# A change to a kernel

A Trainium2 kernel in Tile. Each change is traced through the code before it is run; then its result is given, and at the end why.

## The inputs

From the reference program:

~~~python
D_MODEL = 1024
BATCH = 1
SEQ = 2048
DEPTH = 1
MIX_WIDTH = D_MODEL
ATT_WIDTH = MIX_WIDTH // 2
POOL_WIDTH = MIX_WIDTH - ATT_WIDTH
HEAD_DIM = 64
N_Q_HEADS = ATT_WIDTH // HEAD_DIM
N_KV_HEADS = 2
Q_PER_KV = N_Q_HEADS // N_KV_HEADS
KV_WIDTH = N_KV_HEADS * HEAD_DIM
Q_BLOCK = 128
GRID_W = 64
AXIS_ROPE_DIM = HEAD_DIM // 2
ROPE_THETA = 10000.0
POOL_WINDOWS = (2, 4, 8, 16)
N_POOL_GROUPS = len(POOL_WINDOWS)
POOL_GROUP_DIM = POOL_WIDTH // N_POOL_GROUPS
IN_PROJ_WIDTH = ATT_WIDTH + 2 * KV_WIDTH + POOL_WIDTH
D_FF = 2816
CONV_W = 3
N_MOD = 6
EPS = 1e-6
kernel_name = "hybrid_gqa_pool_convffn_adaln_block"
_drawn_inputs = setup_inputs
def setup_inputs(seed: int = 0) -> dict:
    key = jax.random.key(seed)
    ks = jax.random.split(key, 16)
    f32 = jnp.float32
    nrm = lambda k, shape, s: jax.random.normal(k, shape, f32) * s
    return {
        "x": nrm(ks[0], (BATCH, SEQ, D_MODEL), 1.0),
        "c": nrm(ks[1], (BATCH, D_MODEL), 1.0),
        "w_ada": nrm(ks[2], (DEPTH, D_MODEL, N_MOD * D_MODEL), 0.5 * D_MODEL ** -0.5),
        "b_ada": nrm(ks[3], (DEPTH, N_MOD * D_MODEL), 0.01),
        "norm1_g": 1.0 + nrm(ks[4], (DEPTH, D_MODEL), 0.02),
        "w_in": nrm(ks[5], (DEPTH, D_MODEL, IN_PROJ_WIDTH), D_MODEL ** -0.5),
        "q_norm_g": 1.0 + nrm(ks[6], (DEPTH, HEAD_DIM), 0.02),
        "k_norm_g": 1.0 + nrm(ks[7], (DEPTH, HEAD_DIM), 0.02),
        "w_pool": nrm(ks[8], (DEPTH, N_POOL_GROUPS, POOL_GROUP_DIM, POOL_GROUP_DIM), POOL_GROUP_DIM ** -0.5),
        "pool_scale": 1.0 + nrm(ks[9], (DEPTH, POOL_WIDTH), 0.1),
        "w_out": nrm(ks[10], (DEPTH, MIX_WIDTH, D_MODEL), MIX_WIDTH ** -0.5),
        "norm2_g": 1.0 + nrm(ks[11], (DEPTH, D_MODEL), 0.02),
        "w_up": nrm(ks[12], (DEPTH, D_MODEL, 2 * D_FF), D_MODEL ** -0.5),
        "conv_w": nrm(ks[13], (DEPTH, CONV_W, 2 * D_FF), CONV_W ** -0.5),
        "conv_b": nrm(ks[14], (DEPTH, 2 * D_FF), 0.01),
        "w_down": nrm(ks[15], (DEPTH, D_FF, D_MODEL), D_FF ** -0.5),
    }
def setup_inputs(seed=0):
    import zlib
    import numpy as np
    out = dict(_drawn_inputs(seed))
    spreads = {}
    factors = {'b_ada': 5.252,
     'norm1_g': 8.0,
     'q_norm_g': 8.0,
     'k_norm_g': 8.0,
     'pool_scale': 2.97,
     'norm2_g': 8.0,
     'conv_b': 34.441}
    for name, (base, spread) in spreads.items():
        noise = np.random.default_rng([zlib.crc32(name.encode()), seed]).standard_normal(out[name].shape)
        drawn = base * np.exp(spread * noise) if base else spread * noise
        out[name] = __import__('jax').numpy.asarray(drawn.astype(out[name].dtype))
    for name, factor in factors.items():
        out[name] = (out[name] * factor).astype(out[name].dtype)
    return out
~~~

## The kernel

This version passes the check below. Parts that the changes do not touch are left out, as marked.

~~~python
from contextlib import ExitStack
import numpy as np
import concourse.bass as bass
import concourse.tile as tile
from concourse import mybir
from concourse.masks import make_identity
from concourse._compat import with_exitstack
F32 = mybir.dt.float32
F32R = mybir.dt.float32r
BF16 = mybir.dt.bfloat16
AF = mybir.ActivationFunctionType
ALU = mybir.AluOpType
AX = mybir.AxisListType
PSUM = bass.MemoryType.PSUM
P = 128
T = 2048
D = 1024
KD = D // P
NH = 8
HD = 64
NKV = 2
NG = 4
D_FF = 2816
NF = D_FF // P
EPS = 1e-6
BT = 256
NB = T // BT
QC = 512
NC = T // QC
NKT = T // P
HT = 1024
SL = 342
def step(gen, n=1):
    for _ in range(n):
        try:
            next(gen)
        except StopIteration:
            return False
    return True
def drain(gen):
    for _ in gen:
        pass
@with_exitstack
def hybrid_block(ctx: ExitStack, tc: tile.TileContext, x, c, w_ada, b_ada, norm1_g, w_in,
# ... lines 45 to 47 left out
    V, S, G, PE, SP = nc.vector, nc.scalar, nc.gpsimd, nc.tensor, nc.sync
# ... lines 49 to 54 left out
    def rows(v):
        return v.rearrange("(a p) -> a p", p=P)
# ... lines 57 to 60 left out
    g_scr = tc.dram_tile([P, D], F32, name="g_scr")
    wo_scr = tc.dram_tile([2, D, D], F32, name="wo_scr")
    x1_scr = tc.dram_tile([T, D], F32, name="x1_scr")
    h2_scr = tc.dram_tile([KD, P, T], F32, name="h2_scr")
    r_scr = tc.dram_tile([NH * NC, 2, 1, QC], F32, name="r_scr")
    const = ctx.enter_context(tc.tile_pool(name="const", bufs=1))
    ident = const.tile([P, P], F32, name="ident")
    make_identity(nc, ident)
    identr = const.tile([P, P], F32R, name="identr")
    V.tensor_copy(out=identr, in_=ident)
    ones = const.tile([P, P], F32, name="ones")
    G.memset(ones, 1.0)
    onesz = const.tile([P, 192], F32, name="onesz")
    G.memset(onesz, 0.0)
    G.memset(onesz[:, 64:128], 1.0)
    onesr = const.tile([P, 192], F32R, name="onesr")
    V.tensor_copy(out=onesr, in_=onesz)
    mhalf = const.tile([P, 16], F32, name="mhalf")
    G.memset(mhalf, -0.5)
    cols = const.tile([P, 256], F32, name="cols")
    mod_c = const.tile([P, 4, KD], F32, name="mod_c")
    CC, CB, CN1, CN2, CPS, CCB, CW = 0, 8, 56, 64, 72, 76, 128
    def wcol(tap, j):
        n = tap * 44 + j
        return cols[:, CW + n:CW + n + 1] if n < 128 else cols[:, 120 + n - 128:121 + n - 128]
    def rstd_of(pool, ss, n, inv):
        r = pool.tile([P, n], F32, tag=f"rstd{n}", name="rstd", bufs=2)
        G.tensor_scalar(out=r, in0=ss, scalar1=inv, scalar2=EPS, op0=ALU.mult, op1=ALU.add)
        G.tensor_tensor(out=r, in0=r, in1=mhalf[:, 0:n], op=ALU.pow)
        return r
    with tc.tile_pool(name="p1", bufs=1) as p1, \
            tc.tile_pool(name="ps1", bufs=1, space=PSUM) as ps1:
        wi_hi, wi_lo = ([p1.tile([P, KD, n], F32R, name=f"wi_{nm}{n}") for n in (768, 512)]
                        for nm in ("hi", "lo"))
        def wcols(w, c0, n):
            return w[0][:, :, c0:c0 + n] if c0 < 768 else w[1][:, :, c0 - 768:c0 - 768 + n]
        rows_c = p1.tile([P, 2, BT], F32, tag="hf", name="rows_c", bufs=2)[0:8, 0, 0:P]
        SP.dma_start(out=rows_c, in_=rows(c[0]))
        tpc = ps1.tile([P, 512], F32, tag="tp", name="tpcc", bufs=2)
        PE.transpose(out=tpc[:, 0:8], in_=rows_c, identity=ident[0:8, 0:8])
        cact = const.tile([P, KD], F32, name="cact")
        S.activation(out=cact, in_=tpc[:, 0:8], func=AF.Silu)
        rows_a = p1.tile([P, P], F32, tag="rows", name="rows_a", bufs=2)
        G.memset(rows_a, 0.0)
        SP.dma_start(out=rows_a[8:56], in_=rows(b_ada))
        SP.dma_start(out=rows_a[56:64], in_=rows(norm1_g))
        SP.dma_start(out=rows_a[64:72], in_=rows(norm2_g))
        SP.dma_start(out=rows_a[72:76], in_=rows(pool_scale))
        SP.dma_start(out=rows_a[76:120], in_=rows(conv_b))
        cw = conv_w.rearrange("w (a p) -> (w a) p", p=P)
        SP.dma_start(out=rows_a[120:124], in_=cw[128:132])
        rows_b = p1.tile([P, P], F32, tag="rows", name="rows_b", bufs=2)
        SP.dma_start(out=rows_b, in_=cw[0:128])
        tp = ps1.tile([P, 512], F32, tag="tp", name="tpc", bufs=2)
        PE.transpose(out=tp[:, 0:128], in_=rows_a, identity=ident)
        PE.transpose(out=tp[:, 128:256], in_=rows_b, identity=ident)
        V.tensor_copy(out=cols, in_=tp[:, 0:256])
        g10 = p1.tile([P, 10, HD], F32, name="g10")
        qkrow = p1.tile([P, P], F32, tag="rows", name="qkrow", bufs=2)[0:1, :]
        SP.dma_start(out=qkrow[:, 0:64], in_=q_norm_g.unsqueeze(0))
        SP.dma_start(out=qkrow[:, 64:128], in_=k_norm_g.unsqueeze(0))
        gq = ps1.tile([P, 512], F32, tag="tp", name="gq", bufs=2)
# ... lines 123 to 125 left out
        def big(tag):
            t = p1.tile([P, KD, BT], F32R, tag=tag, name=f"big_{tag}", bufs=2).bitcast(F32)
            t = t.rearrange("p k t -> p (k t)")
            return [t[:, 0:D], t[:, D:2 * D]]
        def small(tag, shape, dtype=F32R, bufs=1):
            t = p1.tile(shape, dtype, tag=tag, name=f"small_{tag}", bufs=bufs)
            if dtype is F32R:
                t = t.bitcast(F32)
            if len(shape) == 3:
                t = t.rearrange("p a b -> p (a b)")
            elif len(shape) == 4:
                t = t.rearrange("p a b c -> p (a b c)")
            return t[:, 0:D]
        BG = V
        def gen_acc(sec, acc, stage, ahead=2, eng=V):
            was = []
            def load(k):
                if k < KD:
                    was.append(stage())
                    SP.dma_start(out=was[k], in_=w_ada[k * P:(k + 1) * P, sec * D:(sec + 1) * D])
# ... lines 146 to 157 left out
        def mod_col(sec, slot, acc):
            ps = ps1.tile([P, 512], F32, tag="pu", name=f"mc{sec}", bufs=2)
            for j in range(KD):
                PE.matmul(ps[:, j:j + 1], acc[:, j * P:(j + 1) * P], ones[:, 0:1], start=True, stop=True)
            tc.keep_in_program_order(
                V.tensor_tensor(out=mod_c[:, slot], in0=ps[:, 0:KD],
                                in1=cols[:, CB + 8 * sec:CB + 8 * sec + 8], op=ALU.add))
        def mod_scale(slot, cn):
            V.scalar_tensor_tensor(out=mod_c[:, slot], in0=mod_c[:, slot], scalar=1.0,
                                   in1=cols[:, cn:cn + 8], op0=ALU.add, op1=ALU.mult)
        def new_acc(sec):
            return p1.tile([P, D], F32, tag="macc", name=f"macc{sec}", bufs=1)
        def stage():
            return p1.tile([P, D], F32, tag="stage", name="stage", bufs=2)
        def gen_col(sec, slot, cn=None):
            acc = new_acc(sec)
            yield from gen_acc(sec, acc, stage, eng=BG)
            for _ in range(4):
                yield
            mod_col(sec, slot, acc)
            if cn is not None:
                mod_scale(slot, cn)
            yield
        def gen_row(sec, slot):
# ... lines 182 to 187 left out
            for n in range(2):
                ps = ps1.tile([P, 512], F32, tag="pu", name=f"mr{sec}_{n}", bufs=2)
# ... lines 190 to 198 left out
            for i, k in enumerate(ks):
# ... lines 200 to 206 left out
                wh = p1.tile([P, D], F32R, tag="woh", name=f"woh{k}", bufs=1)
# ... lines 208 to 213 left out
        def gen_h(b):
            xns = []
            for t in range(2):
                tok = b * BT + t * P
                xt = p1.tile([P, D], F32, tag="xt", name=f"xt{tok}", bufs=3)
                SP.dma_start(out=xt, in_=x[tok:tok + P])
                junk = p1.tile([P, D], BF16, tag="junk", name=f"junk{tok}", bufs=1)
                ss = p1.tile([P, 1], F32, tag="ss", name=f"ss{tok}", bufs=2)
# ... lines 222 to 226 left out
            h_hi = p1.tile([P, KD, BT], F32R, tag="h_hi", name=f"h_hi{b}", bufs=2)
            h_lo = p1.tile([P, KD, BT], F32R, tag="h_lo", name=f"h_lo{b}", bufs=2)
            hts[b] = (h_hi, h_lo)
            for kp in range(KD // 2):
                tp = ps1.tile([P, 2, BT], F32, tag="tp", name=f"tp{b}_{kp}", bufs=2)
                hf = p1.tile([P, 2, BT], F32, tag="hf", name=f"hf{b}_{kp}", bufs=2)
# ... lines 233 to 250 left out
        def stage_a():
            it[0] += 1
            return bufs_a[(it[0] - 1) % len(bufs_a)]
# ... lines 254 to 272 left out
        wp_hi = p1.tile([P, NG, P], F32R, name="wp_hi")
        wp_lo = p1.tile([P, NG, P], F32R, name="wp_lo")
        wps = stage()[:, 0:NG * P].rearrange("p (g d) -> p g d", g=NG)
        SP.dma_start(out=wps, in_=w_pool.rearrange("g c d -> c g d"))
        S.copy(out=wp_hi, in_=wps)
        V.tensor_tensor(out=wp_lo, in0=wps, in1=wp_hi.bitcast(F32), op=ALU.subtract)
        edge = p1.tile([P, NG, 16], F32, name="edge")
# ... lines 280 to 287 left out
        UW = BT + 24
        RB = 0
        prev_u = [None] * NG
        def gen_u(b, us):
            h_hi, h_lo = hts[b]
            last = b == NB - 1
            for g in range(NG):
                u = p1.tile([P, UW], F32, tag=f"u{g}", name=f"u{b}_{g}", bufs=2 + g // 2)
# ... lines 296 to 301 left out
                ps = ps1.tile([P, 512], F32, tag="pu", name=f"pu{b}_{g}", bufs=2)
# ... lines 303 to 312 left out
        def gen_qkv(b, t, chains):
# ... lines 314 to 316 left out
            pa = ps1.tile([P, 512], F32, tag="pq", name=f"pa{tok}", bufs=3)
            pb = ps1.tile([P, 512], F32, tag="pq", name=f"pb{tok}", bufs=3)
# ... lines 319 to 325 left out
            raw = p1.tile([P, 10, HD], F32, tag="raw", name=f"raw{tok}", bufs=2)
# ... lines 327 to 329 left out
            vst = p1.tile([P, NKV, P], F32R, tag="vst", name=f"vst{tok}", bufs=2)
# ... lines 331 to 337 left out
            cs_t = p1.tile([P, 2, HD], F32, tag="rope", name=f"rope{tok}", bufs=2)
            SP.dma_start(out=cs_t, in_=rope[tok:tok + P])
            chains.append((b, tok, raw, cs_t))
        def gen_rope(b, tok, raw, cs_t, res):
            E = V if b >= RB else G
            t1 = p1.tile([P, 10, HD], F32, tag="t1", name=f"t1{tok}", bufs=1)
# ... lines 344 to 346 left out
            ss = p1.tile([P, 10], F32, tag="ss10", name=f"ss10{tok}", bufs=2)
# ... lines 348 to 365 left out
            khl = p1.tile([P, NKV, 4, HD], F32R, tag="khl", name=f"khl{tok}", bufs=1)
# ... lines 367 to 372 left out
            qhl = p1.tile([P, NH, 2, HD], F32R, tag="qhl", name=f"qhl{tok}", bufs=1)
# ... lines 374 to 378 left out
        def gen_tr(tok, qhl, khl):
            for _ in range(4):
                yield
            tr = ps1.tile([P, 4, P], F32R, tag="tr", name=f"trk{tok}", bufs=1)
# ... lines 383 to 388 left out
            kst = p1.tile([P, 2 * NKV, P], F32, tag="kst", name=f"kst{tok}", bufs=1)
# ... lines 390 to 393 left out
            else:
                qst = p1.tile([P, NH, P], F32, tag="qst", name=f"qst{tok}", bufs=1)
            for hb in range(2):
                tr = ps1.tile([P, 4, P], F32R, tag="tr", name=f"tr{tok}_{hb}", bufs=1)
# ... lines 398 to 403 left out
        def windows(b, us):
            last = b == NB - 1
            nout = BT + (8 if last else 0)
            L = 16 + BT + (8 if last else 0)
            res = []
            for g in range(NG):
# ... lines 410 to 412 left out
                for lev in range(g + 1):
                    sh = 1 << lev
                    dst = p1.tile([P, UW], F32, tag=f"win{lev % 2}", name=f"win{b}_{g}_{lev}", bufs=1)
# ... lines 416 to 418 left out
                pf = p1.tile([P, 264], F32, tag="pf", name=f"pf{b}_{g}", bufs=1)
# ... lines 420 to 431 left out
                ph = p1.tile([P, 264], F32R, tag="ph", name=f"ph{b}_{g}", bufs=2)
                pl = p1.tile([P, 264], F32R, tag="pl", name=f"pl{b}_{g}", bufs=2)
# ... lines 434 to 438 left out
        def gen_mix(b, us):
            nout = BT + (8 if b == NB - 1 else 0)
            t0 = b * BT
            mst = [p1.tile([P, NG, 264], F32R, tag=f"mst{i}", name=f"mst{b}_{i}", bufs=1) for i in range(2)]
# ... lines 443 to 446 left out
            for g in range(NG):
# ... lines 448 to 452 left out
                ps = ps1.tile([P, 512], F32, tag="pu", name=f"pm{b}_{g}", bufs=2)
# ... lines 454 to 464 left out
        def chain(*gens):
            for g in gens:
                yield from g
        late = chain(gen_row(2, 0), gen_col(3, 2), gen_col(4, 3, CN2), gen_row(5, 1))
# ... lines 469 to 519 left out
    with tc.tile_pool(name="po", bufs=1, side="right", reuse_waits="tile") as po, \
            tc.tile_pool(name="ps2", bufs=1, space=PSUM, reuse_waits="tile") as ps2:
        ctx2 = ExitStack()
        ctx4 = ExitStack()
        pw = ctx4.enter_context(tc.tile_pool(name="pw", bufs=1, side="right", reuse_waits="tile"))
        px = ctx2.enter_context(tc.tile_pool(name="px", bufs=1, side="right", reuse_waits="tile"))
        p2 = ctx2.enter_context(tc.tile_pool(name="p2", bufs=1, reuse_waits="tile"))
        kA = p2.tile([P, NKV, T], F32R, name="kA")
        kB = p2.tile([P, NKV, T], F32R, name="kB")
        vt = p2.tile([P, NKT, 5 * HD], F32R, name="vt")
        p2.tile([P, QC], F32, tag="att", name="att_place", bufs=1)
        wo = [[pool.tile([P, 4, D], F32R, name=f"wo{half}_{i}") for i in range(2)]
              for half, pool in ((0, po), (1, pw))]
        def load_kv(a):
            for t0, t1 in ((0, T - BT), (T - BT, T)):
                for i, m in enumerate((kA, kB)):
                    G.dma_start(out=m[:, a, t0:t1], in_=k_scr[i, a, :, t0:t1])
                G.dma_start(out=vt[:, t0 // P:t1 // P, 192 * a:192 * a + P],
                            in_=v_scr[t0:t1, a].rearrange("(n p) d -> p n d", p=P))
        def load_wo(half):
            for i, m in enumerate(wo[half]):
                G.dma_start(out=m, in_=wo_scr[i, half * 4 * P:(half + 1) * 4 * P].rearrange(
                    "(k p) n -> p k n", p=P))
        V.tensor_copy(out=vt[:, :, 128:192], in_=ones[:, 0:64].unsqueeze(1).broadcast_to([P, NKT, 64]))
        units = [(c_, h) for c_ in range(NC) for h in range(NH)]
        NU = len(units)
        qtiles = {}
        def load_q(u):
            if u >= NU:
                return
            c_, h = units[u]
            qa = p2.tile([P, QC], F32R, tag="qa", name=f"qa{u}", bufs=3)
            qb = p2.tile([P, QC], F32R, tag="qb", name=f"qb{u}", bufs=3)
            cs = slice(c_ * QC, (c_ + 1) * QC)
            G.dma_start(out=qa, in_=q_scr[h, :, cs])
            G.dma_start(out=qb[0:64], in_=q_scr[h, 0:64, cs])
            qtiles[u] = (qa, qb)
        def gen_max(u):
# ... lines 558 to 560 left out
            mx = p2.tile([P, 4, 4], F32, tag="mx", name=f"mx{u}", bufs=2)
            for jq in range(16):
                for j, qt in ((jq // 4, jq % 4) if u == 0 else (jq % 4, jq // 4),):
                    ps = ps2.tile([P, 512], F32, tag="mx", name=f"pmx{u}_{qt}_{j}", bufs=2)
                    PE.matmul(ps, qa[:, qt * P:(qt + 1) * P], kA[:, a, j * 512:(j + 1) * 512],
                              start=True, stop=True)
                    V.tensor_reduce(out=mx[:, qt, j:j + 1], in_=ps, axis=AX.X, op=ALU.max)
                    yield
            nm = p2.tile([P, 4], F32R, tag="nm", name=f"nm{u}", bufs=2)
            V.tensor_reduce(out=nm, in_=mx, axis=AX.X, op=ALU.max, negate=True)
            row = ps2.tile([P, 512], F32, tag="mx", name=f"row{u}", bufs=2)
            yield
            for qt in range(4):
                PE.matmul(row[0:1, qt * P:(qt + 1) * P], nm[:, qt:qt + 1], identr, start=True, stop=True)
            S.copy(out=qb[64:65, :], in_=row[0:1, :])
            yield
        att = {}
        open_units = {}
        ONE_PE = 2
        E1, E2 = V, G
        def gen_unit(u):
            c_, h = units[u]
            a = h // 4
            qa, qb = qtiles.pop(u)
            acc = p2.tile([P, QC], F32, tag="acc", name=f"acc{u}", bufs=1)
            A = ps2.tile([P, 512], F32, tag="A", name=f"A{u}", bufs=1)
            B = ps2.tile([P, 512], F32, tag="B", name=f"B{u}", bufs=1)
            o64 = slice(64 * a, 64 * a + P)
            pend = []
            first = []
            def pv(kt, ph, pl):
                PE.matmul(A, vt[:, kt, 192 * a:192 * a + P], ph, start=kt == 0, stop=kt == NKT - 1)
                PE.matmul(B, vt[:, kt, 64 + 64 * a:192 + 64 * a], pl, start=kt == 0, stop=False)
                if kt >= NKT - ONE_PE:
                    PE.matmul(B, onesr[:, o64], ph, start=False, stop=False)
            for kt in range(NKT):
                ks = slice(kt * P, (kt + 1) * P)
                s = ps2.tile([P, 512], F32, tag="S", name=f"S{u}_{kt}", bufs=3)
                PE.matmul(s, kA[:, a, ks], qa, start=True, stop=False)
                PE.matmul(s, kB[0:65, a, ks], qb[0:65], start=False, stop=True)
                ph = p2.tile([P, QC], F32R, tag="ph", name=f"ph{u}_{kt}", bufs=4)
                pl = p2.tile([P, QC], F32R, tag="pl", name=f"pl{u}_{kt}", bufs=3)
                S.activation(out=ph, in_=s, func=AF.Exp, scale=0.125)
                S.activation(out=s, in_=s, func=AF.Exp, scale=0.125)
                V.tensor_tensor(out=pl, in0=s, in1=ph.bitcast(F32), op=ALU.subtract)
                if kt == 1:
                    G.tensor_tensor(out=acc, in0=first[0].bitcast(F32), in1=ph.bitcast(F32), op=ALU.add)
                elif 1 < kt < NKT - ONE_PE:
                    G.tensor_tensor(out=acc, in0=acc, in1=ph.bitcast(F32), op=ALU.add)
                first.append(ph)
                pend.append((kt, ph, pl))
                if len(pend) > 2:
                    pv(*pend.pop(0))
                yield
            while pend:
                pv(*pend.pop(0))
                yield
            PE.matmul(B, onesz[:, o64], acc, start=False, stop=True)
            dr = slice(64 * a, 64 * a + 64)
            rr = slice(64 - 64 * a, 128 - 64 * a)
            r0 = 64 - 64 * a
            o1 = p2.tile([P, QC], F32, tag="o1", name=f"o1{u}", bufs=1)
            rb = p2.tile([P, QC], F32, tag="rb", name=f"rb{u}", bufs=1)
            rc = p2.tile([P, 4], F32, tag="rc", name=f"rc{u}", bufs=2)
            S.copy(out=o1[dr], in_=A[rr])
            S.copy(out=o1[r0:r0 + 1], in_=B[r0:r0 + 1])
            V.tensor_tensor(out=o1[dr], in0=A[dr], in1=o1[dr], op=ALU.add)
            V.tensor_tensor(out=o1[dr], in0=B[dr], in1=o1[dr], op=ALU.add)
            if u == NU - 1:
                V.reciprocal(out=o1[r0:r0 + 1], in_=o1[r0:r0 + 1])
                open_units[u] = (o1, o1[r0:r0 + 1], dr)
                yield
                return
            SP.dma_start(out=r_scr[u, 0], in_=o1[r0:r0 + 1])
            SP.dma_start(out=rc, in_=r_scr[u, 0].rearrange("o (p i) -> (o p) i", i=4))
# ... lines 636 to 640 left out
        def finish(u):
            c_, h = units[u]
            o1, rb, dr = open_units.pop(u)
            if u == NU - 1:
                row, rb = rb, ps2.tile([P, 512], F32, tag="A", name="rb_last", bufs=1)
                PE.matmul(rb, ones[64 - dr.start:65 - dr.start, :], row, start=True, stop=True)
            if h == 0:
                pool = po if c_ % 2 else px
                att[c_] = pool.tile([P, 4, QC], F32R, tag="atth", name=f"atth{c_}", bufs=1), \
                    pool.tile([P, 4, QC], F32R, tag="attl", name=f"attl{c_}", bufs=1)
            if h % 2 == 0:
                att["f"] = p2.tile([P, QC], F32, tag="att", name=f"att{u}", bufs=1)
# ... lines 653 to 655 left out
            E = V if u == NU - 1 else E1
            E.tensor_tensor(out=at[lo:lo + 64], in0=o1[dr], in1=rb[dr], op=ALU.mult)
            if h % 2 == 1:
                S.copy(out=ah[:, h // 2], in_=at)
                E = V if u == NU - 1 else E2
                E.tensor_tensor(out=al[:, h // 2], in0=at, in1=ah[:, h // 2].bitcast(F32),
                                op=ALU.subtract)
        def load_mix(c_):
            cs = slice(c_ * QC, (c_ + 1) * QC)
            src = []
            for i in range(2):
                m = pw.tile([P, NG, QC], F32R, tag=f"mix{i}", name=f"mix{i}_{c_}", bufs=1)
                G.dma_start(out=m, in_=mix_scr[i, :, :, cs].rearrange("g p t -> p g t"))
                src.append(m)
            return src
        def gen_half(ps, src, half, t, n, start, stop):
            (sh, sl), (wh, wl) = src, wo[half]
            ts_, ns = slice(t * P, (t + 1) * P), slice(n * 512, (n + 1) * 512)
            i = 0
            for k in range(4):
                for l_, r_ in ((sh, wh), (sh, wl), (sl, wh)):
                    PE.matmul(ps, l_[:, k, ts_], r_[:, k, ns], start=start and i == 0, stop=stop and i == 11)
                    i += 1
                    yield
        def gen_out(c_, half, wait=0):
# ... lines 681 to 684 left out
            if half == 0:
                src = att.pop(c_)
            for t in range(4):
                tok = c_ * QC + t * P
                for n in range(2):
                    ns = slice(n * 512, (n + 1) * 512)
                    x1 = px.tile([P, 512], F32, tag="x1", name=f"x1{tok}_{n}_{half}", bufs=2)
                    SP.dma_start(out=x1, in_=x[tok:tok + P, ns] if half == 1 else x1_scr[tok:tok + P, ns])
                    ps = ps2.tile([P, 512], F32, tag="misc", name=f"po{tok}_{n}_{half}", bufs=1)
                    yield from gen_half(ps, src, half, t, n, True, True)
                    V.tensor_tensor(out=x1, in0=ps, in1=x1, op=ALU.add)
                    SP.dma_start(out=x1_scr[tok:tok + P, ns], in_=x1)
        def gen_ln2(t, x1, junk, hts, bank, stat, wait):
            tok = t * P
            ss = stat.tile([P, 1], F32, tag="ss2", name=f"ss2{tok}", bufs=2)
            S.activation(out=junk(), in_=x1, func=AF.Square, accum_out=ss)
            r = rstd_of(stat, ss, 1, 1.0 / D)
            for _ in range(wait[0]):
                yield
            V.tensor_scalar(out=x1, in0=x1, scalar1=r, scalar2=None, op0=ALU.mult)
            for _ in range(wait[1]):
                yield
            for q in range(2):
                tp = bank(f"tp2{tok}_{q}")
                for i in range(4):
                    k = q * 4 + i
                    PE.transpose(out=tp[:, i * P:(i + 1) * P], in_=x1[:, k * P:(k + 1) * P], identity=ident)
                    yield
                hv = hts(q)
# ... lines 714 to 717 left out
        def ln2_early(t):
            xt = pw.tile([P, NG, QC], F32R, tag="mix0", name=f"lx{t}", bufs=1)
            ht = pw.tile([P, NG, QC], F32R, tag="mix1", name=f"lh{t}", bufs=1)
            xt = xt.bitcast(F32).rearrange("p g t -> p (g t)")
            ht = ht.bitcast(F32).rearrange("p g t -> p (g t)")
            SP.dma_start(out=xt[:, 0:D], in_=x1_scr[t * P:(t + 1) * P])
            yield from gen_ln2(t, xt[:, 0:D], lambda: xt[:, D:2 * D], lambda q: ht[:, q * 512:(q + 1) * 512],
                               lambda nm: ps2.tile([P, 512], F32, tag="misc", name=nm, bufs=1), p2, LW)
        LW = (4, 4)
        tails = []
        def gen_tail_pool(tags, mix):
            for tag, bufs in tags:
                t, n = divmod(len(tails), 2)
                ps = ps2.tile([P, 512], F32, tag=tag, name=f"pt{t}_{n}", bufs=bufs)
                tails.append(ps)
                yield from gen_half(ps, mix, 1, t, n, True, False)
        mix3 = []
        def gen_first():
            mix3.extend(load_mix(NC - 1))
            for _ in range(12):
                yield
            yield from gen_tail_pool((("misc", 1), ("mx", 2), ("mx", 2)), mix3)
# ... lines 740 to 752 left out
        FU = 1
        rate = 0.0
        for u in range(NU):
            nxt = gen_max(u + 1) if u + 1 < NU else iter(())
            if u % NH == 0 and u or u == FU:
                drain(filler)
                c_ = u // NH
# ... lines 760 to 762 left out
            for _ in gen_unit(u):
                n += 1
                step(nxt)
                frac += rate
                while frac >= 1:
                    step(filler)
                    frac -= 1
                if n == 10 and u > 0:
                    finish(u - 1)
                if n == 2:
# ... lines 773 to 787 left out
        pa = ctx3.enter_context(tc.tile_pool(name="pa", bufs=1, reuse_waits="tile"))
        PARTS = ((0, 640, 322), (640, 768, 386), (1408, 640, 322))
        OPS = ("b11", "t2", "b21", "t3", "t1", "t4", "b22")
        def raw4(name):
            return pa.tile([P, D], F32, tag="raw4", name=name, bufs=4)
        def raw2(name):
            return pa.tile([P, 512], F32, tag="raw2", name=name, bufs=3)
        def gen_ops(p, res):
            o0, no, N = PARTS[p]
            pin = tc.keep_in_program_order if p else (lambda i: i)
            t = {}
            for nm in OPS:
                t[nm] = tuple(pa.tile([P, 4, 386], F32R, tag=f"{nm}{i}", name=f"{nm}{i}_{p}", bufs=1)
# ... lines 801 to 805 left out
            for k in range(4):
                hb = []
                for kh in range(2):
                    kk = 4 * kh + k
                    r = raw4(f"hb{p}_{k}_{kh}")[:, 0:2 * N]
                    SP.dma_start(out=r[:, c0:c1], in_=h2_scr[kk, :, lo:hi])
                    S.activation(out=r[:, c0:c1], in_=r[:, c0:c1], func=AF.Identity,
# ... lines 813 to 815 left out
                    if c1 < 2 * N:
                        G.memset(r[:, c1:2 * N], 0.0)
                    hb.append(r)
                    yield
                b11, b12, b21, b22 = hb[0][:, 0:N], hb[0][:, N:2 * N], hb[1][:, 0:N], hb[1][:, N:2 * N]
                def split(nm, src):
                    h_, l_ = t[nm][0][:, k, 0:N], t[nm][1][:, k, 0:N]
                    if p == 0 and nm in ("t1", "t3"):
                        V.tensor_copy(out=h_, in_=src)
                    else:
                        pin(S.copy(out=h_, in_=src))
                    pin(V.tensor_tensor(out=l_, in0=src, in1=h_.bitcast(F32), op=ALU.subtract))
                t1 = raw2(f"t1_{p}_{k}")[:, 0:N]
                G.tensor_tensor(out=t1, in0=b12, in1=b11, op=ALU.subtract)
                t2 = raw2(f"t2_{p}_{k}")[:, 0:N]
                G.tensor_tensor(out=t2, in0=b22, in1=t1, op=ALU.subtract)
                t3 = raw2(f"t3_{p}_{k}")[:, 0:N]
                G.tensor_tensor(out=t3, in0=b22, in1=b12, op=ALU.subtract)
                split("b11", b11)
                split("b21", b21)
                yield
# ... lines 837 to 846 left out
        def gen_w(p, j, res):
            raw = []
            for gv in range(2):
                st = raw4(f"wr{p}_{j}_{gv}").rearrange("p (k f) -> p k f", k=KD)
                f0 = gv * D_FF + j * P
                SP.dma_start(out=st, in_=w_up[:, f0:f0 + P].rearrange("(k p) f -> p k f", p=P))
                raw.append(st.rearrange("p k f -> p (k f)"))
            yield
            g, v = raw
            a11, a12, a21, a22 = g[:, 0:512], g[:, 512:1024], v[:, 0:512], v[:, 512:1024]
            w = {}
            E = V if (p, j) == (0, 0) else G
            def split(nm, src):
                h_ = pv.tile([P, 4, P], F32R, tag="whi", name=f"wh_{nm}{p}_{j}", bufs=7)
                l_ = pv.tile([P, 4, P], F32R, tag="wlo", name=f"wl_{nm}{p}_{j}", bufs=7)
                hf, lf = h_.rearrange("p k f -> p (k f)"), l_.rearrange("p k f -> p (k f)")
                S.copy(out=hf, in_=src)
                eng = V if E is V or PARTS[p][1] < 768 and nm in ("s3", "s4") else G
                eng.tensor_tensor(out=lf, in0=src, in1=hf.bitcast(F32), op=ALU.subtract)
                w[nm] = (h_, l_)
            split("a11", a11)
            yield
            s1, s2 = raw2(f"s1_{p}_{j}"), raw2(f"s2_{p}_{j}")
            E.tensor_tensor(out=s1, in0=a21, in1=a22, op=ALU.add)
            E.tensor_tensor(out=s2, in0=s1, in1=a11, op=ALU.subtract)
            split("s2", s2)
# ... lines 873 to 887 left out
        TW = ((1, 4), (1, 2), (1, 2), (1, 2))
        def gen_tail_att():
            src = att.pop(NC - 1)
            for t in range(4):
                tok = (NC - 1) * QC + t * P
                x1 = pv.tile([P, D], F32, tag=f"y{t}", name=f"x1{tok}", bufs=1)
                SP.dma_start(out=x1, in_=x[tok:tok + P])
                for n in range(2):
                    ns = slice(n * 512, (n + 1) * 512)
                    ps = tails[2 * t + n]
                    yield from gen_half(ps, src, 0, t, n, False, True)
                    V.tensor_tensor(out=x1[:, ns], in0=ps, in1=x1[:, ns], op=ALU.add)
                SP.dma_start(out=x1_scr[tok:tok + P], in_=x1)
                aux.append(gen_ln2(tok // P, x1, lambda: raw2("junk").bitcast(BF16),
                                   lambda q: raw2("ht"), lambda nm: bank(nm), pa, TW[t]))
                step(aux[-1])
        def bank(nm):
            if ps3:
                return ps3[0].tile([P, 512], F32, tag="py", name=nm, bufs=3)
            return ps2.tile([P, 512], F32, tag="S", name=nm, bufs=3)
        ops, wres = {}, {}
        aux, ps3 = [], []
        prep = gen_ops(0, ops)
        while step(rest):
            step(prep)
        drain(rest)
        ctx4.close()
        pv = ctx3.enter_context(tc.tile_pool(name="pv", bufs=1, reuse_waits="tile"))
        wg = gen_w(0, 0, wres)
        n = 0
        for _ in gen_tail_att():
            n += 1
            if n % 4 == 0 and not step(prep):
                step(wg)
        drain(prep)
        drain(wg)
    with tc.tile_pool(name="p3", bufs=1, reuse_waits="tile") as p3, \
            tc.tile_pool(name="ps3", bufs=1, space=PSUM, reuse_waits="tile") as ps3_:
        ps3.append(ps3_)
        def gen_wd(p, j, n, tag=""):
            src = p3.tile([P, 512], F32, tag="wds", name=f"wds{p}_{j}_{n}", bufs=2)
            SP.dma_start(out=src, in_=w_down[j * P:(j + 1) * P, n * 512:(n + 1) * 512])
            yield
            shape = [P, 4, P] if tag else [P, 512]
            pool = pv if tag else p3
            h_ = pool.tile(shape, F32R, tag=tag + "hi" if tag else "wdh", name=f"wdh{p}_{j}_{n}", bufs=7 if tag else 3)
            l_ = pool.tile(shape, F32R, tag=tag + "lo" if tag else "wdl", name=f"wdl{p}_{j}_{n}", bufs=7 if tag else 3)
            if tag:
                h_, l_ = (m.rearrange("p a b -> p (a b)") for m in (h_, l_))
            S.copy(out=h_, in_=src)
            eng = V if PARTS[p][1] < 768 else G
            eng.tensor_tensor(out=l_, in0=src, in1=h_.bitcast(F32), op=ALU.subtract)
            wds[(p, j, n)] = (h_, l_)
            yield
        G1, O0, O1, O2 = 2, 0, 1, 2
        PROD = (("1", "a11", "b11"), ("6", "s2", "t2"), ("2", "a12", "b21"), ("7", "s3", "t3"),
                ("5", "s1", "t1"), ("4", "a22", "t4"), ("3", "s4", "b22"))
        def gen_up(p, j, kmajor, res):
            o0, no, N = PARTS[p]
            w = wres.pop((p, j))
            o = ops[p]
            ug = p3.tile([P, 772], F32, tag="ug", name=f"ug{p}_{j}", bufs=1)
            uv = p3.tile([P, 772], F32, tag="uv", name=f"uv{p}_{j}", bufs=1)
            p1s = p3.tile([P, 386], F32, tag="p1s", name=f"p1s{p}_{j}", bufs=1)[:, 0:N]
            w1 = p3.tile([P, 386], F32, tag="w1", name=f"w1{p}_{j}", bufs=1)[:, 0:N]
            w7 = p3.tile([P, 386], F32, tag="w7", name=f"w7{p}_{j}", bufs=1)[:, 0:N]
            res.append((p, j, ug, uv))
            def bank(i):
                py = kmajor and i < 2
                return ps3_.tile([P, 512], F32, tag="py" if py else "pp", name=f"pp{PROD[i][0]}{p}_{j}",
                                bufs=3 if py else 5)[:, 0:N]
            def prod(ps, i, k):
                (ah, al), (bh, bl) = w[PROD[i][1]], o[PROD[i][2]]
                for m, (l_, r_) in enumerate(((ah, bh), (ah, bl), (al, bh))):
                    mm = PE.matmul(ps, l_[:, k], r_[:, k, 0:N], start=k == 0 and m == 0, stop=k == 3 and m == 2)
                    if kmajor:
                        tc.keep_in_program_order(mm)
                    yield
            def add(i, ps):
                if i == 0:
                    S.copy(out=p1s, in_=ps)
                elif i == 1:
                    V.tensor_tensor(out=w1, in0=ps, in1=p1s, op=ALU.add)
                elif i == 2:
                    V.tensor_tensor(out=ug[:, 0:N], in0=ps, in1=p1s, op=ALU.add)
                elif i == 3:
                    V.tensor_tensor(out=w7, in0=ps, in1=w1, op=ALU.add)
                elif i == 4:
                    V.tensor_tensor(out=uv[:, N:2 * N], in0=ps, in1=w7, op=ALU.add)
                    V.tensor_tensor(out=w1, in0=ps, in1=w1, op=ALU.add)
                elif i == 5:
                    V.tensor_tensor(out=uv[:, 0:N], in0=w7, in1=ps, op=ALU.subtract)
                else:
                    V.tensor_tensor(out=ug[:, N:2 * N], in0=ps, in1=w1, op=ALU.add)
            if kmajor:
                banks = [bank(i) for i in range(7)]
# ... lines 984 to 986 left out
                for i in range(7):
                    add(i, banks[i])
            else:
                for i in range(7):
                    ps = bank(i)
                    for k in range(4):
                        yield from prod(ps, i, k)
                    add(i, ps)
        def gen_gate(p, j, ug, uv):
            o0, no, N = PARTS[p]
            ac = []
            for gv, u in ((0, ug), (1, uv)):
                fj = gv * NF + j
                t_ = p3.tile([P, 768], F32, tag=f"ac{gv}", name=f"ac{gv}{p}_{j}", bufs=1)[:, 0:no]
                S.activation(out=t_, in_=u[:, 1:1 + no], func=AF.Identity,
                             scale=wcol(1, fj), bias=cols[:, CCB + fj:CCB + fj + 1])
                yield
                V.scalar_tensor_tensor(out=t_, in0=u[:, 0:no], scalar=wcol(0, fj), in1=t_,
                                       op0=ALU.mult, op1=ALU.add)
                yield
                V.scalar_tensor_tensor(out=t_, in0=u[:, 2:2 + no], scalar=wcol(2, fj), in1=t_,
                                       op0=ALU.mult, op1=ALU.add)
                if gv == 0:
                    S.activation(out=t_, in_=t_, func=AF.Silu)
                yield
                ac.append(t_)
            ag, av = ac
            V.tensor_tensor(out=ag, in0=ag, in1=av, op=ALU.mult)
            gh = p3.tile([P, 768], F32R, tag="gh", name=f"gh{p}_{j}", bufs=2)[:, 0:no]
            gl = p3.tile([P, 768], F32R, tag="gl", name=f"gl{p}_{j}", bufs=2)[:, 0:no]
            S.copy(out=gh, in_=ag)
            yield
            V.tensor_tensor(out=gl, in0=ag, in1=gh.bitcast(F32), op=ALU.subtract)
            gres[(p, j)] = (gh, gl)
            yield
        def down(p, js, n, t):
            ns = slice(n * 512, (n + 1) * 512)
            ts_ = slice(t * P, (t + 1) * P)
            ps = ps3_.tile([P, 512], F32, tag="py", name=f"py{p}_{js[0]}_{t}_{n}", bufs=3)
            i = 0
            for j in js:
                (gh, gl), (dh, dl) = gres[(p, j)], wds[(p, j, n)]
                for l_, r_ in ((gh, dh), (gh, dl), (gl, dh)):
                    PE.matmul(ps, l_[:, ts_], r_, start=i == 0, stop=i == 3 * len(js) - 1)
                    i += 1
            if js[0] == 0:
                S.copy(out=ys[t][:, ns], in_=ps)
            else:
                V.tensor_tensor(out=ys[t][:, ns], in0=ps, in1=ys[t][:, ns], op=ALU.add)
        def gen_down(p, js, n):
            for t in range(PARTS[p][1] // P):
                down(p, js, n, t)
                yield
        def gen_finish(p, n):
            ns = slice(n * 512, (n + 1) * 512)
            gb = p3.tile([P, 512], F32, tag="wds", name=f"gb{p}_{n}", bufs=2)
            SP.dma_start(out=gb, in_=g_scr[:, ns])
            for t in range(PARTS[p][1] // P):
                tok = PARTS[p][0] + t * P
                xr = raw2(f"xr{p}_{n}_{t}")
                SP.dma_start(out=xr, in_=x1_scr[tok:tok + P, ns])
                yt = ys[t][:, ns]
                V.tensor_tensor(out=yt, in0=yt, in1=gb, op=ALU.mult)
                V.tensor_tensor(out=yt, in0=yt, in1=xr, op=ALU.add)
                SP.dma_start(out=out[tok:tok + P, ns], in_=yt)
                yield
        def chain2(*gens):
            for g in gens:
                yield from g
        gres, wds = {}, {}
        seq = [(p, j) for p in range(len(PARTS)) for j in range(NF)]
        L = NF - 1
        gate = iter(())
        held = iter(())
        fin = iter(())
        for idx, (p, j) in enumerate(seq):
            nt = PARTS[p][1] // P
            nxt = gen_w(*seq[idx + 1], wres) if idx + 1 < len(seq) else iter(())
            late = (lambda p=p, j=j: chain2(gen_down(p, (j - 2,), 0), gen_down(p, (j - 2,), 1)))
            dn = late() if 2 <= j < L else iter(())
            if j == 2:
                drain(fin)
                while aux:
                    drain(aux.pop(0))
                ys = [(pv if t < 5 else p3).tile([P, D], F32, tag=f"y{t}", name=f"y{p}_{t}", bufs=1)
                      for t in range(nt)]
            wdg = chain2(*(gen_wd(p, j - 1, n) for n in range(1 if j == L else 2))) if j >= 1 else iter(())
            res = []
            n = 0
            done = 0
            for _ in gen_up(p, j, j == 0 and p > 0, res):
                n += 1
                if n % 11 == 3:
                    step(nxt)
                if n % 8 == 4:
                    step(gate)
                if n in (8, 20, 50, 60):
                    step(wdg)
                if (n - 4) * 2 * nt >= done * 78:
                    step(dn)
                    done += 1
                if n % 14 == 9:
                    step(fin)
                if aux and n % 4 == 1 and not step(aux[0]):
                    aux.pop(0)
            drain(dn)
            drain(gate)
            drain(nxt)
            drain(wdg)
            drain(held)
            held = iter(())
            if p > 0 and j == 0:
                fin = chain2(fin, gen_finish(p - 1, 1))
            gate = gen_gate(*res[0])
            if j < L:
                continue
            if p + 1 < len(PARTS):
                opg = gen_ops(p + 1, ops)
                for n in range(2):
                    dn = gen_down(p, (L - 2,), n)
                    while step(dn):
                        step(gate, G1)
                        step(opg, O1 if n else O0)
                    drain(gen_wd(p, L if n == 0 else L - 1, n))
                drain(gate)
                dn = gen_down(p, (L - 1, L), 0)
                while step(dn):
                    step(opg, O2)
                drain(gen_wd(p, L, 1))
                drain(opg)
                held = gen_down(p, (L - 1, L), 1)
                fin = gen_finish(p, 0)
            else:
                wdg = chain2(gen_wd(p, L, 0, "w"), gen_wd(p, L - 1, 1, "w"), gen_wd(p, L, 1, "w"))
                dn = late()
                while step(dn):
                    step(gate)
                    step(wdg)
                drain(gate)
                drain(wdg)
                gb = raw4("gb_last")
                SP.dma_start(out=gb, in_=g_scr)
                for t in range(nt):
                    tok = PARTS[p][0] + t * P
                    xr = raw4(f"xr_last{t}")
                    SP.dma_start(out=xr, in_=x1_scr[tok:tok + P])
                    for n in range(2):
                        ns = slice(n * 512, (n + 1) * 512)
                        down(p, (L - 1, L), n, t)
                        yt = ys[t][:, ns]
                        V.tensor_tensor(out=yt, in0=yt, in1=gb[:, ns], op=ALU.mult)
                        V.tensor_tensor(out=yt, in0=yt, in1=xr[:, ns], op=ALU.add)
                        SP.dma_start(out=out[tok:tok + P, ns], in_=yt)
_INS = ["x", "c", "w_ada", "b_ada", "norm1_g", "w_in", "q_norm_g", "k_norm_g", "w_pool", "pool_scale",
        "w_out", "norm2_g", "w_up", "conv_w", "conv_b", "w_down"]
def _rope_table():
    f32 = np.float32
    row = np.repeat(np.arange(T // 64), 64).astype(f32)
    col = np.tile(np.arange(64), T // 64).astype(f32)
    inv = (f32(1.0) / np.power(f32(10000.0), np.arange(0, 32, 2, dtype=f32) / f32(32))).astype(f32)
    tab = np.zeros((T, 2, HD), f32)
    for ax, pos in enumerate((row, col)):
        ang = (pos[:, None] * inv[None, :]).astype(f32)
        cs, sn = np.cos(ang).astype(f32), np.sin(ang).astype(f32)
        o = 32 * ax
        tab[:, 0, o:o + 16] = cs
        tab[:, 0, o + 16:o + 32] = cs
        tab[:, 1, o:o + 16] = -sn
        tab[:, 1, o + 16:o + 32] = sn
    return tab
def kernel(**inputs):
    import concourse.bacc as bacc
# ... lines 1159 to 1161 left out
    for name in _INS:
        a = np.ascontiguousarray(inputs[name])
        arrays[f"in_{name}_dram"] = a
        args.append(nc.dram_tensor(f"in_{name}_dram", a.shape, mybir.dt.from_np(a.dtype),
# ... lines 1166 to 1168 left out
    args.append(nc.dram_tensor("in_rope_dram", tab.shape, F32, kind="ExternalInput").ap())
    args.append(nc.dram_tensor("out_0_dram", (1, T, D), F32, kind="ExternalOutput").ap())
    with tile.TileContext(nc) as tc:
        hybrid_block(tc, *args)
    r = run_bass_kernel_spmd(nc, [arrays], core_ids=[0])
    return r.results[0]["out_0_dram"]
~~~

## The check

Each version is built for the chip and then run in the instruction-level simulator with its race detector on. The run must end, and the outputs must be finite and agree with the reference within bounds. A version can fail by a data race, a semaphore race, a deadlock, NaN or inf, wrong values, a read of memory that it has not written, or a refusal by the build. The simulator fills memory that was never written with NaN and refuses most reads of bytes that still belong to an earlier tile. Tile gives a tile its slot at its first write; tiles of one tag take their slots in the order in which the code first writes them, while other ready work may be reordered; a deadlock over slots is found when the kernel is built.

## Change 1, to the kernel above

~~~diff
--- before.py
+++ after.py
@@ -1050,6 +1050,25 @@
                 V.tensor_tensor(out=yt, in0=yt, in1=xr, op=ALU.add)
                 SP.dma_start(out=out[tok:tok + P, ns], in_=yt)
                 yield
+        gb_last = []
+        def gen_last(p):
+            gb = p3.tile([P, D], F32, tag="y5", name="gb_last", bufs=1)
+            gb_last.append(gb)
+            SP.dma_start(out=gb, in_=g_scr)
+            todo = []
+            nt = PARTS[p][1] // P
+            for t in range(nt + 1):
+                if t < nt:
+                    tok = PARTS[p][0] + t * P
+                    xr = raw4(f"xr_last{t}")
+                    SP.dma_start(out=xr, in_=x1_scr[tok:tok + P])
+                    G.tensor_tensor(out=ys[t], in0=ys[t], in1=gb, op=ALU.mult)
+                    todo.append((ys[t], xr))
+                if t > 0:
+                    yt, xr = todo.pop(0)
+                    V.tensor_tensor(out=yt, in0=yt, in1=xr, op=ALU.add)
+                yield
+                yield
         def chain2(*gens):
             for g in gens:
                 yield from g
@@ -1071,6 +1090,10 @@
                 ys = [(pv if t < 5 else p3).tile([P, D], F32, tag=f"y{t}", name=f"y{p}_{t}", bufs=1)
                       for t in range(nt)]
             wdg = chain2(*(gen_wd(p, j - 1, n) for n in range(1 if j == L else 2))) if j >= 1 else iter(())
+            end = idx + 1 == len(seq)
+            if end:
+                wdg = chain2(wdg, gen_wd(p, L - 1, 1, "w"), gen_wd(p, L, 0, "w"), gen_wd(p, L, 1, "w"))
+                dn = gen_last(p)
             res = []
             n = 0
             done = 0
@@ -1080,7 +1103,7 @@
                     step(nxt)
                 if n % 8 == 4:
                     step(gate)
-                if n in (8, 20, 50, 60):
+                if n in (8, 20, 50, 60) or end and n % 8 == 0:
                     step(wdg)
                 if (n - 4) * 2 * nt >= done * 78:
                     step(dn)
@@ -1117,26 +1140,34 @@
                 held = gen_down(p, (L - 1, L), 1)
                 fin = gen_finish(p, 0)
             else:
-                wdg = chain2(gen_wd(p, L, 0, "w"), gen_wd(p, L - 1, 1, "w"), gen_wd(p, L, 1, "w"))
-                dn = late()
-                while step(dn):
-                    step(gate)
-                    step(wdg)
                 drain(gate)
-                drain(wdg)
-                gb = raw4("gb_last")
-                SP.dma_start(out=gb, in_=g_scr)
-                for t in range(nt):
+                halves = [(t, n) for t in range(nt) for n in range(2)]
+                ps_of = {}
+                def part(i, js):
+                    t, n = halves[i]
+                    if i not in ps_of:
+                        tag, bufs = ("pp", 5) if i in (3, 4, 5, 6, 7) else ("py", 3)
+                        ps_of[i] = ps3_.tile([P, 512], F32, tag=tag, name=f"pl{t}_{n}", bufs=bufs)
+                    ps = ps_of[i]
+                    for j_ in js:
+                        (gh, gl), (dh, dl) = gres[(p, j_)], wds[(p, j_, n)]
+                        for m, (l_, r_) in enumerate(((gh, dh), (gh, dl), (gl, dh))):
+                            PE.matmul(ps, l_[:, t * P:(t + 1) * P], r_, start=j_ == L - 2 and m == 0,
+                                      stop=j_ == L and m == 2)
+                    if js[-1] < L:
+                        return
+                    ns = slice(n * 512, (n + 1) * 512)
                     tok = PARTS[p][0] + t * P
-                    xr = raw4(f"xr_last{t}")
-                    SP.dma_start(out=xr, in_=x1_scr[tok:tok + P])
-                    for n in range(2):
-                        ns = slice(n * 512, (n + 1) * 512)
-                        down(p, (L - 1, L), n, t)
-                        yt = ys[t][:, ns]
-                        V.tensor_tensor(out=yt, in0=yt, in1=gb[:, ns], op=ALU.mult)
-                        V.tensor_tensor(out=yt, in0=yt, in1=xr[:, ns], op=ALU.add)
-                        SP.dma_start(out=out[tok:tok + P, ns], in_=yt)
+                    yt = ys[t][:, ns]
+                    yg = p3.tile([P, 512], F32, tag="wds", name=f"yg{t}_{n}", bufs=2)
+                    V.tensor_tensor(out=yg, in0=ps, in1=gb_last[0][:, ns], op=ALU.mult)
+                    V.tensor_tensor(out=yt, in0=yg, in1=yt, op=ALU.add)
+                    SP.dma_start(out=out[tok:tok + P, ns], in_=yt)
+                for i in range(5):
+                    part(i, (L - 2, L - 1))
+                for i in range(5):
+                    part(i, (L,))
+                    part(5 + i, (L - 2, L - 1, L))
 _INS = ["x", "c", "w_ada", "b_ada", "norm1_g", "w_in", "q_norm_g", "k_norm_g", "w_pool", "pool_scale",
         "w_out", "norm2_g", "w_up", "conv_w", "conv_b", "w_down"]
 def _rope_table():
~~~

### Trace

1. The hunks, in order.
 - New `gen_last(p)`: `gb` in p3 under tag `"y5"` (bufs 1), five `raw4` tiles `xr`, a GpSimd multiply of `ys[t]` by `gb`, and a Vector add of `xr`.
 - `end` at the last `idx`: `wdg` gains three `gen_wd(..., "w")`, and `dn` becomes `gen_last(p)`.
 - `step(wdg)` also runs at `n % 8 == 0` when `end`.
 - The final branch drops `late()`, the wdg drain, `gb_last` in raw4 and the `down(p, (L - 1, L), ...)` calls. It adds `part(i, js)`: ten PSUM tiles over `py` (3) and `pp` (5), plus `yg` under tag `"wds"` (bufs 2), reading `gres` for j = 19, 20, 21.

2. Which contributions are in `ys` when `gen_last` scales it? For p = 2, nt = 640 / 128 = 5 and L = 21. `dn = late() if 2 <= j < L` runs gen_down for j - 2 = 0..18, and `drain(dn)` at j = 20 finishes 18. The parts then add 19, 20 and 21, each multiplied by `gb` through `yg`. The sum ((0..18)·gb + x1) + (19..21)·gb is the same value as before, so the algebra holds.

3. The `y5` slot: it is first written for p = 1, where nt = 6 and `t < 5` fails for t = 5. Its last uses are in `gen_finish(1, 1)`, drained by `drain(fin)` at p = 2, j = 2. The p = 2 list has only t = 0..4, all in pv. The slot is free for `gb`, and the shape [P, D] matches.

4. `gen_last` against `raw4` (bufs 4): at t = 0 `xr_last0` is loaded; at t = 1 `xr_last1`, then the add with xr0; at t = 4 `xr_last4` takes the slot of xr0, whose add came at t = 1. The adds of t = 0..3 need nothing later. The two `wr` tiles of j = 21 were consumed by gen_w, drained one iteration earlier; `nxt` is empty now. The generator has 12 yields. Stepping at `(n - 4) * 10 >= done * 78` over n = 1..84 gives about 11 steps, and `drain(dn)` finishes it. GpSimd touches only SBUF here, so its operands are legal.

5. `wds` names: (19, 0) and (19, 1) come at j = 20, and (20, 0) from the untagged `range(1 if j == L else 2)` chain. These are three `wdh` tiles against bufs 3, with no later one, so all three may stay live.

6. The `"w"` tiles use `whi`/`wlo` (bufs 7), which hold the seven weights of j = 21. Stepping at n = 8, 16, 20, 24, 32, 40, 48, 50 first writes (20, 1) at n = 24, (21, 0) at n = 40 and (21, 1) at n = 50. Products take 12 yields each, so those of a11, s2 and a12 end at n = 12, 24 and 36. The full order of `split` calls in gen_w is in left-out lines; only a11 then s2 is printed. The weights' readers do not depend on the down parts, and nothing printed here shows a fault.

7. PSUM assignment in `part`: i = 0, 1, 2 use `py`, i = 3..7 use `pp`, and i = 8, 9 use `py` again. `py` has 3 slots, so i = 8 needs one of i = 0, 1, 2 released. A tile is released only after its matmuls with j = 21 and the `yg` read of `ps`. The `pp` ones number five against five slots, with gen_up's tiles released by its `add` calls.

8. How many `gh`/`gl` tiles must live together? In gen_gate: `gh = p3.tile([P, 768], F32R, tag="gh", ..., bufs=2)`, and likewise `gl`. The diff leaves bufs at 2. gh19 is written by the gate stepped during j = 20, gh20 during j = 21, and gh21 by `drain(gate)` in the final branch. Three generations share two slots, so the first write of gh21 must wait until gh19 (or gh20) has no reader left.

9. Who reads gh19 and gh20? `part(i, (L - 2, L - 1))` for i = 0..4 and `part(5 + i, (L - 2, L - 1, L))` for i = 0..4. So ten halves read both, including i = 8 and i = 9. In the removed code all ten reads of gh19 came through `late()`, whose PSUM tiles stopped at j = 19, were evacuated to `ys`, and never needed gh21. That closed the generation; the new code has no such point.

10. Can reordering save it? Suppose the scheduler hoists every ready matmul. Halves 0..7 can do j = 19 and 20, holding py slots 0..2 and pp slots 0..4. Half 8's first matmul, `start=j_ == L - 2`, needs a `py` slot. All three py slots hold halves 0, 1, 2, which wait for `part(i, (L,))`, meaning the matmuls on gh21.

11. Following the cycle: gh21's first write, `S.copy(out=gh, in_=ag)`, waits for the slot of gh19 or gh20. Both wait for half 8's matmuls with j = 19 and 20. Those wait for a py bank from half 0, 1 or 2. Each of these waits for its matmul on gh21. No edge can be removed by scheduling, since two slots cannot hold three tiles and three banks cannot hold four.

12. In plain code order it is even tighter: `part(0, (L,))` precedes `part(5, (L - 2, ...))` on TensorE, and the Trainium skill's tensor engine page states that matmuls start and complete in program order. The `gl` tag has the same bufs 2 and the same cycle.

13. Remaining places: `yg` under `wds` with bufs 2 is written by Vector and read by the next Vector add, so its slots turn over. `V.tensor_tensor(out=yg, in0=ps, in1=gb...)` takes one PSUM input, within the limit on the PSUM page of the Trainium skill. The weight dictionary has every (j, n) key before use: the wdg chain needs about nine steps and gets more. SBUF gains no new tag, and no tile larger than the others of its tag, so there is no space question.

14. Weighing: the arithmetic, names, operands and the reused y5 and raw4 slots all close. The circular wait over `gh`/`gl` and `py` is certain on every schedule and is met while slots are allocated at build. The forecast is a deadlock.

Verdict before the run: it deadlocks (chance of passing: 4 in 100).

### Result

The version deadlocked.

~~~text
DeadlockException: Deadlock detected!
Tile gh2_21_28818 (needed by I-28820, InstTensorCopy from kernel.py::1017) is waiting for a slot of tag 'gh' of pool 'p3' (bufs=2); all of that tag's slots are held by gh2_19_28570, gh2_20_28761.
Tile pl4_0_28927 (needed by I-28928, InstMatmult from kernel.py::1155) is waiting for a slot of tag 'py' of pool 'ps3' (bufs=3); all of that tag's slots are held by pl0_0_28822, pl0_1_28829, pl1_0_28836.
If the tiles on a line above must be live at the same time, raise bufs= for their tag or give some of them another tag.
  line 1202, in kernel: with tile.TileContext(nc) as tc:
~~~

## Trying a fix

Step 11's cycle is the message: gh2_21 waits on gh2_19 and gh2_20; pl4_0, half 8, waits on pl0_0, pl0_1 and pl1_0. The repair needs a third live `gh`/`gl` home without more SBUF: the `b11` pair in `pa`, dead after the last `gen_up`.

~~~diff
--- before.py
+++ after.py
@@ -1013,6 +1013,10 @@
             ag, av = ac
             V.tensor_tensor(out=ag, in0=ag, in1=av, op=ALU.mult)
-            gh = p3.tile([P, 768], F32R, tag="gh", name=f"gh{p}_{j}", bufs=2)[:, 0:no]
-            gl = p3.tile([P, 768], F32R, tag="gl", name=f"gl{p}_{j}", bufs=2)[:, 0:no]
+            if (p, j) == seq[-1]:
+                gh, gl = (pa.tile([P, 4, 386], F32R, tag=f"b11{i}", name=f"gz{i}_{p}_{j}", bufs=1)
+                          .rearrange("p k t -> p (k t)")[:, 0:no] for i in range(2))
+            else:
+                gh = p3.tile([P, 768], F32R, tag="gh", name=f"gh{p}_{j}", bufs=2)[:, 0:no]
+                gl = p3.tile([P, 768], F32R, tag="gl", name=f"gl{p}_{j}", bufs=2)[:, 0:no]
             S.copy(out=gh, in_=ag)
             yield
~~~

The last pair now waits only for the `b11` products of j = 21, which need none of the final halves, so halves 0 to 2 can finish and return their `py` banks. A row of 4 × 386 = 1544 elements holds 640, and the tag keeps its shape, so likely no space is added. The remaining risk is a fault hidden until now in the `whi`/`wlo` turnover, where part of the split order is left out; it looks small. Chance of passing: 89 in 100.

The patched version passed the check.

The pass confirms that the cycle is gone and that the last pair fits in the `b11` tags; it does not single out the `whi`/`wlo` turnover that the forecast feared, and it was not run on a chip. The patch cures the fault for the check. It gives up no part of the change: the `b11` readers precede the last `gen_gate` anyway. That its tags add no space rested on a left-out line, marked likely.

## Why change 1 failed

The rule comes from the check: a tile takes its slot at its first write, and tiles of one tag are first written in code order, so half 8 cannot overtake halves 0, 1 and 2 in `py`. Before the change, the `late()` of the last branch summed j = 19 alone and evacuated each bank into `ys`, which released that `gh` slot without needing the pair of j = 21, with the same `bufs=2`.

On a chip. The build stops while the instructions are being ordered, so no program exists and nothing reaches a chip.

The trace in hindsight. Steps 8 to 11 decided it, and they hold: three generations of `gh` over two slots, and a later half, half 8, in need of a bank whose holders wait for the third generation. Step 12's plain-order cycle and its `gl` twin are not in the message; the reported cycle goes through half 8. The patched version moves `gl` along with `gh`, so the twin is gone too. Step 6 named the left-out `split` calls and rested nothing on them. The patched version's pass settles, for the check, the doubt there and the reuse of `y5`, `raw4`, `wds` and the weights in steps 3, 4 and 13.

To carry over. When a change regroups a matmul accumulation so that open PSUM tiles span more generations of an operand, count the operand tiles live at once against `bufs`, and check whether a later PSUM tile that reads the older generations waits for a bank whose release needs the operand that has no slot.
